# A change to a kernel

A Trainium2 kernel in raw Bass. Each change is traced through the code before it is run; then its result is given, and at the end why.

## The inputs

From the reference program:

~~~python
D_MODEL = 1024
BATCH = 1
SEQ = 256
DEPTH = 1
CHUNK = 64
WINDOW = 128
WINDOW_CHUNKS = WINDOW // CHUNK
HEAD_DIM = 64
N_Q_HEADS = D_MODEL // HEAD_DIM
N_KV_HEADS = 2
GQA_GROUP = N_Q_HEADS // N_KV_HEADS
ATTN_DIM = N_Q_HEADS * HEAD_DIM
KV_DIM = N_KV_HEADS * HEAD_DIM
POOL_WINDOWS = (2, 4, 8, 16)
N_POOL_GROUPS = len(POOL_WINDOWS)
POOL_DIM = D_MODEL // 2
POOL_GROUP_DIM = POOL_DIM // N_POOL_GROUPS
SPLITS = [ATTN_DIM, ATTN_DIM + KV_DIM, ATTN_DIM + 2 * KV_DIM,
          ATTN_DIM + 2 * KV_DIM + POOL_DIM, ATTN_DIM + 2 * KV_DIM + POOL_DIM + D_MODEL]
IN_DIM = ATTN_DIM + 2 * KV_DIM + POOL_DIM + 2 * D_MODEL
N_EXPERTS = 32
TOP_K = 4
D_FF = D_MODEL
SWIGLU_ALPHA = 1.702
SWIGLU_LIMIT = 7.0
MOE_BLOCK = 256
LN_EPS = 1e-5
DEEPNORM_ALPHA = (2 * DEPTH) ** 0.25
DEEPNORM_BETA = (8 * DEPTH) ** -0.25
NEG_INF = -1e30
kernel_name = "hybrid_swa_sink_pool_moe_deepnorm"
_drawn_inputs = setup_inputs
def setup_inputs(seed: int = 0) -> dict:
    key = jax.random.key(seed)
    ks = jax.random.split(key, 20)
    L, D = DEPTH, D_MODEL
    nrm = lambda k, shape, s: jax.random.normal(k, shape, jnp.float32) * s
    return {
        "x": nrm(ks[0], (BATCH, SEQ, D), 1.0),
        "w_in": nrm(ks[1], (L, D, IN_DIM), D ** -0.5),
        "b_in": nrm(ks[2], (L, IN_DIM), 0.01),
        "sinks": nrm(ks[3], (L, N_Q_HEADS), 0.5),
        "w_o_attn": nrm(ks[4], (L, ATTN_DIM, D), ATTN_DIM ** -0.5),
        "w_pool_mix": nrm(ks[5], (L, N_POOL_GROUPS, POOL_GROUP_DIM, POOL_GROUP_DIM), POOL_GROUP_DIM ** -0.5),
        "pool_scale": 1.0 + nrm(ks[6], (L, POOL_DIM), 0.02),
        "w_o_pool": nrm(ks[7], (L, POOL_DIM, D), POOL_DIM ** -0.5),
        "w_out": nrm(ks[8], (L, D, D), DEEPNORM_BETA * D ** -0.5),
        "ln1_g": 1.0 + nrm(ks[9], (L, D), 0.02),
        "ln1_b": nrm(ks[10], (L, D), 0.02),
        "w_router": nrm(ks[11], (L, D, N_EXPERTS), D ** -0.5),
        "b_router": nrm(ks[12], (L, N_EXPERTS), 0.01),
        "w_gu": nrm(ks[13], (L, N_EXPERTS, D, 2 * D_FF), D ** -0.5),
        "b_gu": nrm(ks[14], (L, N_EXPERTS, 2 * D_FF), 0.01),
        "w_down": nrm(ks[15], (L, N_EXPERTS, D_FF, D), DEEPNORM_BETA * D_FF ** -0.5),
        "b_down": nrm(ks[16], (L, N_EXPERTS, D), 0.01),
        "ln2_g": 1.0 + nrm(ks[17], (L, D), 0.02),
        "ln2_b": nrm(ks[18], (L, D), 0.02),
    }
def setup_inputs(seed=0):
    import zlib
    import numpy as np
    out = dict(_drawn_inputs(seed))
    spreads = {}
    factors = {'b_in': 8.0,
     'sinks': 8.0,
     'pool_scale': 4.711,
     'b_router': 3.417,
     'b_gu': 8.0,
     'b_down': 8.0,
     'ln2_g': 2.872,
     'ln2_b': 2.903}
    for name, (base, spread) in spreads.items():
        noise = np.random.default_rng([zlib.crc32(name.encode()), seed]).standard_normal(out[name].shape)
        drawn = base * np.exp(spread * noise) if base else spread * noise
        out[name] = __import__('jax').numpy.asarray(drawn.astype(out[name].dtype))
    for name, factor in factors.items():
        out[name] = (out[name] * factor).astype(out[name].dtype)
    return out
~~~

## The kernel

This version passes the check below. Parts that the changes do not touch are left out, as marked.

~~~python
from contextlib import ExitStack
import concourse.bass as bass
from concourse import mybir
F32 = mybir.dt.float32
BF16 = mybir.dt.bfloat16
I32 = mybir.dt.int32
U32 = mybir.dt.uint32
ALU = mybir.AluOpType
ACT = mybir.ActivationFunctionType
AX = mybir.AxisListType
P = 128
D = 1024
SEQ = 256
NT = SEQ // P
KD = D // P
CH = 64
HD = 64
NH = D // HD
NKV = 2
NG = 4
PAD = 16
NE = 32
TOPK = 4
F = D
CAP = 64
ROUNDS = SEQ // CAP
SLOTS = 12
GU_CHUNKS = KD
DN_CHUNKS = KD // 2
SLOT = 2 * D
ALPHA = 2 ** 0.25
EPS = 1e-5
NEG = -1e30
SW_ALPHA = 1.702
SW_LIMIT = 7.0
# ... lines 36 to 39 left out
TURNS = (["x0", "x1", "x2", "x3", "k", "v", "rows", "q0", "q1", "q2", "q3", "u0", "u1", "ga0"]
# ... lines 41 to 46 left out
def turn(name):
    t = TURNS.index(name)
    return t % 4, t // 4
def build_layer(nc, x, w_in, b_in, sinks, w_o_attn, w_pool_mix, pool_scale, w_o_pool, w_out, ln1_g, ln1_b,
                w_router, b_router, w_gu, b_gu, w_down, b_down, ln2_g, ln2_b, out):
    ctx = ExitStack()
    with ctx:
        def sb(name, shape, dt=F32):
            return ctx.enter_context(nc.sbuf_tensor(name, shape, dt))
        def sem(name):
            return ctx.enter_context(nc.semaphore(name))
        ring = sb("ring", [P, SLOTS, SLOT])
        xs = sb("xs", [P, NT, D])
# ... lines 60 to 65 left out
        work = sb("work", [P, 2 * NH * P])
        bias3 = sb("bias3", [3 * NE, 3 * D], BF16)
        sel3 = sb("sel3", [3 * NE, NE], BF16)
        one_e = sb("one_e", [3 * NE, 2, CAP], BF16)
        oT = sb("oT", [P, 2 * NG * (PAD + SEQ)])
        ident = sb("ident", [P, P])
        before = sb("before", [P, P], BF16)
# ... lines 73 to 83 left out
        stats = sb("stats", [P, NT, 2, 6])
        mv = sb("mv", [P, NT, 2])
        rstd = sb("rstd", [P, NT, 1])
# ... lines 87 to 97 left out
        most = sb("most", [P, 1])
        most_i = sb("most_i", [P, 1], I32)
        qT = qln[:, :].rearrange("p (m s) -> p m s", m=KD)
        ln_g, ln_b = qln[:, 0:D], qln[:, D:2 * D]
        uT = ur[:, 0:NG * (PAD + SEQ)].rearrange("p (g s) -> p g s", g=NG)
        rT = ur[:, NG * (PAD + SEQ):].rearrange("p (g s) -> p g s", g=NG)
        wmix = small[:, 0:512].rearrange("p (g n) -> p g n", g=NG)
        vs = small[:, 512:1024].rearrange("p (c n) -> p c n", c=4)
        kT = small[:, 1024:1536].rearrange("p (i s) -> p i s", i=NKV)
        bv = small[:, 1536:1664]
        rows = small[0:33, 1664:1792]
        hit, hitg = [work[:, 3584 - i * 512:3840 - i * 512].rearrange("p (t s e) -> p t s e", t=NT, s=TOPK)
                     for i in range(2)]
        sums = [oT[:, i * NG * (PAD + SEQ):(i + 1) * NG * (PAD + SEQ)].rearrange("p (g s) -> p g s", g=NG)
                for i in range(2)]
        o_heads = oT[:, 0:KD * SEQ].rearrange("p (m s) -> p m s", m=KD)
# ... lines 114 to 121 left out
        spreadT = work[:, 3072:3584].rearrange("p (t h q) -> p t h q", t=NT, h=2)
        flat = feat[:, :, :].rearrange("p k s -> p (k s)")
        ye = [flat[:, h * 512:(h + 1) * 512] for h in range(2)]
        pick = work[:, 3840:4096].rearrange("p (t i j) -> p t i j", t=NT, i=2)
        spread = flat[:, 1024:1408].rearrange("p (t i j) -> p t i j", t=NT, i=3)
        annex = ([probs[:, t, :] for t in range(NT)] + [small[:, :], ur[:, 0:SLOT], oT[:, 0:SLOT]]
                 + [gates[:, a, :, :].rearrange("p k s -> p (k s)") for a in range(2)])
        wide = ctx.enter_context(nc.psum_tensor("wide", [P, 4, 512], F32))
        bank = [ctx.enter_context(nc.psum_tensor(f"bank{i}", [P, 512], F32)) for i in range(4)]
        scores = wide[:, :, :].rearrange("p b (h k) -> p (b h) k", k=P)
        gate_ps, up_ps, down_ps, turn_ps = bank
# ... lines 133 to 148 left out
        merged = sem("merged")
        var_ready = sem("var_ready")
        std_ready = sem("std_ready")
        normed = sem("normed")
        ln1_in = sem("ln1_in")
        ln2_in = sem("ln2_in")
        v_moved = sem("v_moved")
# ... lines 156 to 165 left out
        zeros_ready = sem("zeros_ready")
        dve_step = sem("dve_step")
# ... lines 168 to 174 left out
        one_ready = sem("one_ready")
        gathered = sem("gathered")
# ... lines 177 to 188 left out
        spreadT_ready = sem("spreadT_ready")
        down_done = sem("down_done")
        ye_ready = sem("ye_ready")
        moe_done = sem("moe_done")
        out_done = sem("out_done")
        w_in_v = w_in[0].rearrange("(k p) n -> p k n", p=P)
        def slot(i, **kw):
            return ring[:, i, :].rearrange("p (k n) -> p k n", **kw)
        MIX = ([f"q{j}" for j in range(4)] + ["u0", "u1"] + [f"ga{j}" for j in range(4)]
# ... lines 198 to 200 left out
        LAST = {name: {"op": f"yp{2 * int(name[-1]) + 1}", "oa": f"ya{name[-1]}", "wo": "h11"}.get(name[:2], name)
# ... lines 202 to 206 left out
        def _(sp):
# ... lines 208 to 223 left out
            def wait_step(name):
                i, before_ = turn(name)
                sp.wait_ge(bank_full[i], before_ + 1)
# ... lines 227 to 258 left out
            def load_chunk(e, i, dst, got):
                if i < GU_CHUNKS:
                    sp.dma_start(dst, gu_v[e, i]).then_inc(got, 16)
                else:
                    sp.dma_start(dst.rearrange("p (k n) -> p k n", k=2), dn_v[e, i - GU_CHUNKS]).then_inc(got, 16)
            front, rear = range(len(annex)), range(len(annex), SLOTS)
            def load_first(q, e, chunks):
                for i in chunks:
                    sp.wait_ge(slot_free[i], q if i in front else 2 * q)
                    load_chunk(e, i, ring[:, i, :], slot_full[i])
            def load_second(q, e, chunks, fresh=False):
                for i in chunks:
                    if i in front:
                        if not fresh:
                            sp.wait_ge(annex_free[i], q)
                        load_chunk(e, i, annex[i], annex_full[i])
                    else:
                        sp.wait_ge(slot_free[i], 2 * q + 1)
                        load_chunk(e, i, ring[:, i, :], slot_full[i])
# ... lines 278 to 291 left out
            def load_on(q, e):
                load_first(q + 1, e + 2, front)
                load_second(q, e + 1, rear)
                load_second(q + 1, e + 3, front)
                load_first(q + 1, e + 2, rear)
# ... lines 297 to 300 left out
            with sp.Fori(1, NE // 2 - 2) as q:
                load_on(q, 2 * q)
            last = NE // 2 - 1
            load_first(last, NE - 2, front)
            load_second(last - 1, NE - 3, rear)
            load_second(last, NE - 1, range(1))
            load_first(last, NE - 2, rear)
            load_second(last, NE - 1, range(1, len(annex)))
            load_second(last, NE - 1, rear)
            sp.wait_ge(flag_ready, 1)
            over = sp.value_load(most_i[0:1, 0:1], min_val=0, max_val=SEQ)
            with sp.If(over > CAP):
                with sp.Fori(1, ROUNDS) as r:
                    with sp.Fori(0, NE // 2) as m:
                        load_first(r * (NE // 2) + m, 2 * m, range(SLOTS))
                        load_second(r * (NE // 2) + m, 2 * m + 1, range(SLOTS))
            for t in range(NT):
                for half in range(2):
                    sp.wait_ge(normed, 2 * (NT + t) + half + 1)
                    cut = slice(half * 512, (half + 1) * 512)
                    sp.dma_start(out[0, t * P:(t + 1) * P, cut], xs[:, t, cut]).then_inc(out_done, 16)
            sp.wait_ge(out_done, 16 * NT * 2)
        @block.gpsimd
        def _(pool):
            pool.memset(ident[:, :], 0.0).then_inc(consts, 1)
            pool.memset(ones[:, :], 1.0).then_inc(consts, 1)
            pool.memset(sel3[:, :], 0.0).then_inc(consts, 1)
            pool.wait_ge(consts, 3)
            pool.affine_select(out=ident[:, :], in_=ident[:, :], compare_op=ALU.not_equal, fill=1.0, base=0,
                               pattern=[[-1, P]], channel_multiplier=1).then_inc(consts, 1)
            pool.memset(vs[0:CH, 0, :], 0.0).then_inc(consts, 1)
            pool.memset(ur[:, 0:NG * (PAD + SEQ)], 0.0).then_inc(consts, 1)
            pool.memset(oT[:, :], 0.0).then_inc(consts, 1)
            pool.memset(zeros[:, :], 0.0).then_inc(consts, 1)
            pool.affine_select(out=before[:, :], in_=ones[:, :], compare_op=ALU.is_gt, fill=0.0, base=0,
                               pattern=[[1, P]], channel_multiplier=-1).then_inc(consts, 1)
            pool.iota(slot_no[:, :, :], pattern=[[0, 2], [1, CAP]], base=0, channel_multiplier=0,
                      allow_small_or_imprecise_dtypes=True).then_inc(consts, 1)
            pool.iota(inv_n[:, :], pattern=[[1, PAD]], base=1, channel_multiplier=0,
                      allow_small_or_imprecise_dtypes=True).then_inc(consts, 1)
            for i in range(3):
                pool.affine_select(out=sel3[:, :], in_=sel3[:, :], compare_op=ALU.not_equal, fill=1.0,
                                   base=-i * NE, pattern=[[-1, NE]], channel_multiplier=1).then_inc(consts, 1)
                pool.wait_ge(consts, 12 + i)
            pool.wait_ge(bias_in, 6 * 16)
            step = 0
            for i in range(3):
                for j in range(i, 3):
                    rows_ = slice(j * NE, (j + 1) * NE)
                    pool.tensor_copy(bias3[rows_, :], bias_raw[rows_, :]).then_inc(pool_step, 1)
                step += 3 - i
                pool.wait_ge(pool_step, step)
                for j in range(i + 1, 3):
                    rows_ = slice(j * NE, (j + 1) * NE)
                    pool.tensor_tensor(bias_raw[rows_, :], bias_raw[rows_, :], bias3[rows_, :],
                                       ALU.subtract).then_inc(pool_step, 1)
                step += 2 - i
                pool.wait_ge(pool_step, step)
            pool.sem_inc(bias_split, 1)
        CONSTS = 14
        @block.scalar
        def _(act):
            def full(name):
                i, before_ = turn(name)
                act.wait_ge(bank_full[i], before_ + 1)
                return bank[i]
            def free(name):
                return bank_free[turn(name)[0]]
            def turn_x(c):
                t, g = c // 2, c % 2
                ps = full(f"x{c}")
                act.activation(feat[:, 4 * g:4 * g + 4, t * P:(t + 1) * P],
                               ps[:, :].rearrange("p (k s) -> p k s", k=4), ACT.Copy).then_inc(free(f"x{c}"), 1)
# ... lines 374 to 407 left out
            def turn_probs(t):
                for c in (0, 2):
                    name = f"pt{t}{c}"
                    ps = full(name)
                    act.activation(probsT[t][:, 4 * c:4 * c + 4, :],
                                   ps[:, :].rearrange("p (h q) -> p h q", h=4), ACT.Copy).then_inc(free(name), 1)
# ... lines 414 to 421 left out
            def root(i):
                act.wait_ge(var_ready, i + 1)
                act.activation(rstd[:, i % NT, :], rstd[:, i % NT, :], ACT.Sqrt).then_inc(std_ready, 1)
            for t in range(NT):
                root(t)
                for g in range(2):
                    ps = full(f"t{2 * t + g}")
                    act.activation(feat[:, 4 * g:4 * g + 4, t * P:(t + 1) * P],
                                   ps[:, :].rearrange("p (k s) -> p k s", k=4),
                                   ACT.Copy).then_inc(free(f"t{2 * t + g}"), 1)
            act.wait_ge(normed, 2 * NT)
            act.dma_start(ln_g, ln2_g[0].partition_broadcast(P)).then_inc(ln2_in, 16)
            act.dma_start(ln_b, ln2_b[0].partition_broadcast(P)).then_inc(ln2_in, 16)
            act.wait_ge(top_shift, 1)
            act.activation(tex[:, :, :], tex[:, :, :], ACT.Exp).then_inc(top_exp, 1)
            def take_gathered(q):
                act.wait_ge(gathered, q + 1)
                for i, ps in enumerate((turn_ps, down_ps)):
                    ins = act.activation(xg[:, 4 * i:4 * i + 4, :, :],
                                         ps[:, :].rearrange("p (k i j) -> p k i j", k=4, i=2), ACT.Copy)
                ins.then_inc(xg_ready, 1)
            def take_sigmoid(n):
                act.wait_ge(gate_clamped, n + 1)
                act.activation(sig, gate_c, ACT.Sigmoid, scale=SW_ALPHA).then_inc(sig_ready, 1)
            def take_rows(n, i):
                act.wait_ge(down_done, n + 1)
                for h in range(2):
                    part = slice(CAP * (h ^ i), CAP * (h ^ i) + CAP)
                    ins = act.activation(ye[h][part, :], down_ps[part, :], ACT.Copy)
                ins.then_inc(ye_ready, 1)
            def pair(q, more=True):
                take_sigmoid(2 * q)
                take_rows(2 * q, 0)
                take_sigmoid(2 * q + 1)
                if more:
                    take_gathered(q + 1)
                act.wait_ge(spread_turned, q + 1)
                act.activation(spreadT, gate_ps[:, :].rearrange("p (t h q) -> p t h q", t=NT, h=2),
                               ACT.Copy).then_inc(spreadT_ready, 1)
                take_rows(2 * q + 1, 1)
# ... lines 462 to 477 left out
        def _(pe):
            pe.wait_ge(consts, 4)
            def take(name):
                i, before_ = turn(name)
                if before_:
                    pe.wait_ge(bank_free[i], before_)
                return bank[i]
            def full(name):
                return bank_full[turn(name)[0]]
# ... lines 487 to 512 left out
            def project(name, weight, rhs, ks):
                ps = take(name)
                for i in range(2):
                    for k in range(ks):
                        mm = pe.matmul(ps[:, i * SEQ:(i + 1) * SEQ], weight(k, i), rhs(k),
                                       start=(k == 0), stop=(k == ks - 1))
                mm.then_inc(full(name), 1)
            def from_x(name):
                s = MIX.index(name) % SLOTS
                pe.wait_ge(mix_in[name], 16)
                project(name, lambda k, i: slot(s, k=KD)[:, k, i * P:(i + 1) * P], lambda k: xT[:, k, :], KD)
# ... lines 524 to 642 left out
                pe.wait_ge(bank_free[turn(name)[0]], turn(name)[1] + 1)
            for ps in (down_ps, turn_ps):
                pe.matmul(ps[:, :], zeros[:, 0:P], zeros[:, :], start=True, stop=False, skip_group_check=True)
            def gather_first(t):
                for k in range(KD):
                    mm = pe.matmul((turn_ps, down_ps)[k // 4][:, (k % 4) * P:(k % 4 + 1) * P],
                                   xs[:, t, k * P:(k + 1) * P], pick[:, t, :, :],
                                   start=False, stop=(t == NT - 1), skip_group_check=True)
                return mm
            gather_first(0)
            pe.wait_ge(chosen_ready, 2)
            ps = take("rank1")
            pe.matmul(ps[:, 0:NE], ones[:, :], chosen[:, 0, :], start=True, stop=False)
            pe.matmul(ps[:, 0:NE], before[:, :], chosen[:, 1, :], start=False, stop=True)
            pe.matmul(ps[:, NE:2 * NE], ones[:, :], chosen[:, 0, :], start=True, stop=False)
            pe.matmul(ps[:, NE:2 * NE], ones[:, :], chosen[:, 1, :], start=False,
                      stop=True).then_inc(full("rank1"), 1)
            pe.wait_ge(pick_ready, 1)
            gather_first(1).then_inc(gathered, 1)
            def gather(q):
                pe.wait_ge(pick_ready, q + 1)
                for k in range(KD):
                    for t in range(NT):
                        mm = pe.matmul((turn_ps, down_ps)[k // 4][:, (k % 4) * P:(k % 4 + 1) * P],
                                       xs[:, t, k * P:(k + 1) * P], pick[:, t, :, :],
                                       start=(t == 0), stop=(t == NT - 1))
                mm.then_inc(gathered, 1)
            def combine(t, half, stop):
                return pe.matmul(wide[:, 2 * t + half, :], spreadT[:, t, half, :], ye[half],
                                 start=False, stop=stop, skip_group_check=True)
            def gate_up(n, i, spot):
                pieces = [(ps, half, (2 * c + half) * 512) for c, ps in enumerate((gate_ps, up_ps)) for half in range(2)]
                def bias(piece, start):
                    ps, half, col = piece
                    return pe.matmul(ps[half * CAP:(half + 1) * CAP, :], one_e[:, i, :], bias3[:, col:col + 512],
                                     start=start, stop=not start)
                for piece in pieces[:3]:
                    bias(piece, True)
                for k in range(GU_CHUNKS):
                    w, got, count, freed = spot(k)
                    pe.wait_ge(got, count)
                    for j, (ps, half, col) in enumerate(pieces):
                        last = k == GU_CHUNKS - 1
                        mm = pe.matmul(ps[half * CAP:(half + 1) * CAP, :], xg[:, k, i, :], w[:, col:col + 512],
                                       start=(k == 0 and j == 3), stop=(last and j < 3))
                        if last and j == 1:
                            mm.then_inc(gate_done, 1)
                    mm.then_inc(freed, 1)
                bias(pieces[3], False).then_inc(up_done, 1)
            def turn_act(n):
                pe.wait_ge(act_ready, n + 1)
                for f in range(4):
                    mm = pe.transpose(turn_ps[:, f * P:(f + 1) * P], up_c[:, f * P:(f + 1) * P], ident[:, :])
                mm.then_inc(act_turned, 1)
            def down(n, i, spot):
                pe.wait_ge(actT_ready, n + 1)
                pe.wait_ge(ye_ready, n + 1)
                def bias(half, start):
                    part = CAP * (half ^ i)
                    return pe.matmul(down_ps[part:part + CAP, :], one_e[:, i, :],
                                     bias3[:, 2 * D + half * 512:2 * D + (half + 1) * 512],
                                     start=start, stop=not start)
                bias(0, True)
                for k in range(KD):
                    w, got, count, freed = spot(GU_CHUNKS + k // 2)
                    if k % 2 == 0:
                        pe.wait_ge(got, count)
                    for half in range(2):
                        part = CAP * (half ^ i)
                        mm = pe.matmul(down_ps[part:part + CAP, :], actT[:, k % 4, k // 4, :],
                                       w[:, (k % 2) * D + half * 512:(k % 2) * D + (half + 1) * 512],
                                       start=(k == 0 and half == 1), stop=(k == KD - 1 and half == 0))
                    if k % 2:
                        mm.then_inc(freed, 1)
                bias(1, False).then_inc(down_done, 1)
            def first_spot(q):
                return lambda c: (ring[:, c, :], slot_full[c], 16 * (q + 1 if c < len(annex) else 2 * q + 1),
                                  slot_free[c])
            def second_spot(q):
                return lambda c: ((annex[c], annex_full[c], 16 * (q + 1), annex_free[c]) if c < len(annex) else
                                  (ring[:, c, :], slot_full[c], 16 * (2 * q + 2), slot_free[c]))
            def pair(q, more=True):
                n = 2 * q
                first, second = first_spot(q), second_spot(q)
                pe.wait_ge(xg_ready, q + 1)
                pe.wait_ge(spreadT_ready, q + 1)
                pe.wait_ge(one_ready, q + 1)
                gate_up(n, 0, first)
                pe.wait_ge(ye_ready, n + 1)
                for t in range(NT):
                    for half in range(2):
                        mm = combine(t, half, False)
                mm.then_inc(combined, 1)
                turn_act(n)
                down(n, 0, first)
                gate_up(n + 1, 1, second)
                if more:
                    pe.wait_ge(ye_ready, n + 2)
                    gather(q + 1)
                    pe.wait_ge(xg_ready, q + 2)
                turn_act(n + 1)
                pe.wait_ge(spread_ready, q + 1)
                for t in range(NT):
                    for h in range(2):
                        mm = pe.transpose(gate_ps[:, (2 * t + h) * P:(2 * t + h + 1) * P],
                                          spread[:, t, h:h + 2, :].rearrange("p i j -> p (i j)"), ident[:, :])
                mm.then_inc(spread_turned, 1)
                down(n + 1, 1, second)
# ... lines 751 to 755 left out
            over = pe.value_load(most_i[0:1, 0:1], min_val=0, max_val=SEQ)
            with pe.If(over > CAP):
                pe.wait_ge(ye_ready, NE + 1)
                gather(NE // 2)
                with pe.Fori(NE // 2, ROUNDS * NE // 2 - 1) as q:
                    pair(q)
                pair(ROUNDS * NE // 2 - 1, more=False)
                pe.wait_ge(ye_ready, ROUNDS * NE + 1)
            pe.wait_ge(ye_ready, NE + 1)
            for t in range(NT):
                for half in range(2):
                    combine(t, half, True).then_inc(moe_done, 1)
        @block.vector
        def _(dve):
            done = [0]
            def then(ins):
                done[0] += 1
                ins.then_inc(dve_step, 1)
                dve.wait_ge(dve_step, done[0])
            def full(name):
                i, before_ = turn(name)
                dve.wait_ge(bank_full[i], before_ + 1)
                return bank[i]
            def free(name):
                return bank_free[turn(name)[0]]
# ... lines 781 to 857 left out
            def turn_probs(t):
                for c in (1, 3):
                    name = f"pt{t}{c}"
                    ps = full(name)
                    dve.tensor_copy(probsT[t][:, 4 * c:4 * c + 4, :],
                                    ps[:, :].rearrange("p (h q) -> p h q", h=4)).then_inc(free(name), 1)
            def take_attended(t):
                for half in range(2):
                    c = 2 * t + half
                    name = f"o{t}{half}"
                    ps = full(name)
                    dve.tensor_copy(o_heads[:, :, c * CH:(c + 1) * CH],
                                    ps[:, :].rearrange("p (m q) -> p m q", m=KD)).then_inc(free(name), 1)
# ... lines 871 to 873 left out
            for a, branch in ((1, "yp"), (0, "ya")):
                for j in range(4):
# ... lines 876 to 880 left out
                    dve.tensor_tensor(g, g, ps[:, :].rearrange("p (i s) -> p i s", i=2),
                                      ALU.mult).then_inc(free(name), 1)
                    if a == 0:
                        dve.wait_ge(free(name), turn(name)[1] + 1)
                        dve.tensor_tensor(feat[:, 2 * j:2 * j + 2, :], g, gates[:, 1, 2 * j:2 * j + 2, :],
                                          ALU.add).then_inc(merged, 1)
            def layer_norm(t, i, parts, vectors_in):
                for half in range(2):
                    z = xs[:, t, half * 512:(half + 1) * 512]
                    ps, freed = parts(half)
                    ins = dve.scalar_tensor_tensor(out=z, in0=z, scalar=ALPHA, in1=ps, op0=ALU.mult, op1=ALU.add)
                    then(ins)
                    if freed is not None:
                        dve.sem_inc(freed, 1)
                    then(dve.bn_stats(stats[:, t, half, :], z))
                then(dve.bn_aggr(mv[:, t, :], stats[:, t, :, :]))
                dve.tensor_scalar(rstd[:, t, :], mv[:, t, 1:2], EPS, None, ALU.add).then_inc(var_ready, 1)
                z = xs[:, t, :]
                dve.wait_ge(vectors_in, 32)
                then(dve.scalar_tensor_tensor(out=z, in0=z, scalar=mv[:, t, 0:1], in1=ln_g, op0=ALU.subtract,
                                              op1=ALU.mult))
                dve.wait_ge(std_ready, i + 1)
                then(dve.reciprocal(rstd[:, t, :], rstd[:, t, :]))
                for half in range(2):
                    cut = slice(half * 512, (half + 1) * 512)
                    dve.scalar_tensor_tensor(out=z[:, cut], in0=z[:, cut], scalar=rstd[:, t, :], in1=ln_b[:, cut],
                                             op0=ALU.mult, op1=ALU.add).then_inc(normed, 1)
            for t in range(NT):
                layer_norm(t, t, lambda half: (full(f"h{t}{half}")[:, :], free(f"h{t}{half}")), ln1_in)
            dve.wait_ge(late_in, 3 * 16)
            expert_no = slot_no[:, 0, 0:NE]
            def choose(t):
                ps = full(f"logits{t}")
                dve.tensor_tensor(logit[:, t, :], ps[:, 0:NE], br_b[:, :], ALU.add).then_inc(free(f"logits{t}"), 1)
                dve.wait_ge(free(f"logits{t}"), turn(f"logits{t}")[1] + 1)
                then(dve.max(top[:, t, :], logit[:, t, :]))
                then(dve.max_index(topi[:, t, :], top[:, t, :], logit[:, t, :]))
                then(dve.tensor_copy(topf[:, t, :], topi[:, t, 0:TOPK]))
                then(dve.tensor_tensor(hit[:, t, :, :], expert_no.unsqueeze(1).to_broadcast([P, TOPK, NE]),
                                       topf[:, t, :].unsqueeze(2).to_broadcast([P, TOPK, NE]), ALU.is_equal))
                then(dve.tensor_reduce(rank1[:, t, :], hit[:, t, :, :].rearrange("p s e -> p e s"), AX.X, ALU.add))
                dve.tensor_copy(chosen[:, t, :], rank1[:, t, :]).then_inc(chosen_ready, 1)
            def pick_tile(q, t):
                for i in range(2):
                    ins = dve.tensor_scalar(pick[:, t, i, :], slot_no[:, 0, :],
                                            rank_n[:, t, bass.ds(2 * q + i, 1)], None, ALU.is_equal)
                return ins
            def place(t, ranks):
                then(dve.scalar_tensor_tensor(out=rank1[:, t, :], in0=ranks, scalar=1.0, in1=rank1[:, t, :],
                                              op0=ALU.add, op1=ALU.mult))
                then(dve.tensor_scalar(rank_n[:, t, 0:NE], rank1[:, t, :], 1.0, None, ALU.subtract))
            choose(0)
            dve.wait_ge(rank0_done, 1)
            place(0, rank0_ps)
            pick_tile(0, 0).then_inc(pick_first, 1)
            choose(1)
            ps = full("rank1")
            place(1, ps[:, 0:NE])
            pick_tile(0, 1).then_inc(pick_ready, 1)
            dve.tensor_tensor(tex[:, :, :], top[:, :, 0:TOPK], top[:, :, 0:1].to_broadcast([P, NT, TOPK]),
                              ALU.subtract).then_inc(top_shift, 1)
            def pick_pair(q):
                for t in range(NT):
                    ins = pick_tile(q, t)
                ins.then_inc(pick_ready, 1)
            then(dve.tensor_reduce(most[:, :], ps[:, NE:2 * NE], AX.X, ALU.max))
            dve.tensor_copy(most_i[:, :], most[:, :]).then_inc(flag_ready, 1)
            then(dve.memset(rank_n[:, :, ROUNDS * NE:], -1.0))
            for r in range(1, ROUNDS):
# ... lines 950 to 959 left out
            then(dve.tensor_reduce(gate1[:, :, :], hitg.rearrange("p t s e -> p t e s"), AX.X, ALU.add))
            for r in range(ROUNDS):
                then(dve.tensor_copy(gate_n[:, :, r * NE:(r + 1) * NE], gate1[:, :, :]))
            for h in range(2):
                dve.memset(ye[h], 0.0).then_inc(zeros_ready, 1)
            dve.memset(spreadT, 0.0).then_inc(zeros_ready, 1)
            dve.wait_ge(zeros_ready, 3)
            dve.sem_inc(ye_ready, 1)
            dve.sem_inc(spreadT_ready, 1)
            def swiglu(n):
                dve.wait_ge(gate_done, n + 1)
                dve.tensor_scalar(gate_c, gate_ps[:, :], SW_LIMIT, None, ALU.min).then_inc(gate_clamped, 1)
                dve.wait_ge(up_done, n + 1)
                dve.tensor_scalar(up_c, up_ps[:, :], -SW_LIMIT, SW_LIMIT, ALU.max, ALU.min).then_inc(up_clamped, 1)
                dve.wait_ge(gate_clamped, n + 1)
                dve.wait_ge(up_clamped, n + 1)
                dve.scalar_tensor_tensor(out=up_c, in0=up_c, scalar=1.0, in1=gate_c, op0=ALU.add,
                                         op1=ALU.mult).then_inc(gated, 1)
                dve.wait_ge(gated, n + 1)
                dve.wait_ge(sig_ready, n + 1)
                dve.tensor_tensor(up_c, up_c, sig, ALU.mult).then_inc(act_ready, 1)
                dve.wait_ge(act_turned, n + 1)
                dve.tensor_copy(actT, turn_ps[:, :].rearrange("p (f h j) -> p f h j", f=4, h=2)).then_inc(actT_ready, 1)
            def pair(q, e, starting=False):
                if not starting:
                    dve.wait_ge(down_done, 2 * q)
                for i in range(2):
                    ins = dve.tensor_copy(one_e[:, i, :], sel3[:, bass.ds(e + i, 1)].to_broadcast([3 * NE, CAP]))
                ins.then_inc(one_ready, 1)
                dve.wait_ge(gathered, q + 1)
                pick_pair(q + 1)
                if not starting:
                    dve.wait_ge(spread_turned, q)
                for t in range(NT):
                    for i in range(2):
                        ins = dve.tensor_scalar(spread[:, t, i::2, :], slot_no[:, 0:2 - i, :],
                                                rank_n[:, t, bass.ds(2 * q + i, 1)],
                                                gate_n[:, t, bass.ds(2 * q + i, 1)], ALU.is_equal, ALU.mult)
                ins.then_inc(spread_ready, 1)
                swiglu(2 * q)
                swiglu(2 * q + 1)
            pair(0, 0, starting=True)
            with dve.Fori(1, NE // 2) as q:
                pair(q, 2 * q)
# ... lines 1004 to 1006 left out
                with dve.Fori(1, ROUNDS) as r:
                    with dve.Fori(0, NE // 2) as m:
                        pair(r * (NE // 2) + m, 2 * m)
            def moe_sum(t, half):
                dve.wait_ge(moe_done, 2 * t + half + 1)
                return wide[:, 2 * t + half, :], None
            for t in range(NT):
                layer_norm(t, NT + t, lambda half: moe_sum(t, half), ln2_in)
INS = ["x", "w_in", "b_in", "sinks", "w_o_attn", "w_pool_mix", "pool_scale", "w_o_pool", "w_out", "ln1_g", "ln1_b",
       "w_router", "b_router", "w_gu", "b_gu", "w_down", "b_down", "ln2_g", "ln2_b"]
def kernel(**inputs):
    import numpy as np
    import concourse.bacc as bacc
    from concourse.bass_utils import run_bass_kernel_spmd
    nc = bacc.Bacc("TRN2", target_bir_lowering=False, num_devices=1)
    arrays, args = {}, []
    for name in INS:
        a = np.ascontiguousarray(inputs[name])
        arrays[f"in_{name}_dram"] = a
        args.append(nc.dram_tensor(f"in_{name}_dram", a.shape, mybir.dt.from_np(a.dtype), kind="ExternalInput").ap())
    args.append(nc.dram_tensor("out_dram", (1, SEQ, D), F32, kind="ExternalOutput").ap())
    build_layer(nc, *args)
    r = run_bass_kernel_spmd(nc, [arrays], core_ids=[0])
    return r.results[0]["out_dram"]
~~~

## The check

Each version is built for the chip and then run in the instruction-level simulator with its race detector on. The run must end, and the outputs must be finite and agree with the reference within bounds. A version can fail by a data race, a semaphore race, a deadlock, NaN or inf, wrong values, a read of memory that it has not written, or a refusal by the build. The simulator fills memory that was never written with NaN and refuses most reads of bytes that still belong to an earlier tile. The race detector takes semaphore waits and drains, with what follows from them, as order. Queue order serves between TensorE's matmuls and transposes, except in the row-tile case below; on another engine it does not order a compute instruction's write after an earlier compute instruction's read, whatever the distance. It also counts as data races, when nothing orders them, two engines on one PSUM bank and 32-partition quadrant, reads included; two matmuls from different row tiles of one tiling mode into one bank and quadrant; and two Pool instructions in which different Q7 cores both read or both write the same 16 partitions, the cores being counted from each operand's start partition. A wait on an engine's compute instruction covers its earlier compute instructions. Most reads of SBUF or PSUM bytes last written under another tensor's name are refused, padding included.

## Change 1, to the kernel above

~~~diff
--- before.py
+++ after.py
@@ -98,6 +98,7 @@
         most = sb("most", [P, 1])
         most_i = sb("most_i", [P, 1], I32)
         qT = qln[:, :].rearrange("p (m s) -> p m s", m=KD)
+        halves = (slice(0, 512), slice(512, D))
         ln_g, ln_b = qln[:, 0:D], qln[:, D:2 * D]
         uT = ur[:, 0:NG * (PAD + SEQ)].rearrange("p (g s) -> p g s", g=NG)
         rT = ur[:, NG * (PAD + SEQ):].rearrange("p (g s) -> p g s", g=NG)
@@ -106,8 +107,6 @@
         kT = small[:, 1024:1536].rearrange("p (i s) -> p i s", i=NKV)
         bv = small[:, 1536:1664]
         rows = small[0:33, 1664:1792]
-        hit, hitg = [work[:, 3584 - i * 512:3840 - i * 512].rearrange("p (t s e) -> p t s e", t=NT, s=TOPK)
-                     for i in range(2)]
         sums = [oT[:, i * NG * (PAD + SEQ):(i + 1) * NG * (PAD + SEQ)].rearrange("p (g s) -> p g s", g=NG)
                 for i in range(2)]
         o_heads = oT[:, 0:KD * SEQ].rearrange("p (m s) -> p m s", m=KD)
@@ -124,6 +123,8 @@
         ye = [flat[:, h * 512:(h + 1) * 512] for h in range(2)]
         pick = work[:, 3840:4096].rearrange("p (t i j) -> p t i j", t=NT, i=2)
         spread = flat[:, 1024:1408].rearrange("p (t i j) -> p t i j", t=NT, i=3)
+        hit, hitg = [a.rearrange("p (t s e) -> p t s e", t=NT, s=TOPK)
+                     for a in (work[:, 3584:3840], flat[:, 1408:1664])]
         annex = ([probs[:, t, :] for t in range(NT)] + [small[:, :], ur[:, 0:SLOT], oT[:, 0:SLOT]]
                  + [gates[:, a, :, :].rearrange("p k s -> p (k s)") for a in range(2)])
         wide = ctx.enter_context(nc.psum_tensor("wide", [P, 4, 512], F32))
@@ -149,6 +150,9 @@
         merged = sem("merged")
         var_ready = sem("var_ready")
         std_ready = sem("std_ready")
+        scale_ready = sem("scale_ready")
+        pool_normed = sem("pool_normed")
+        centered = sem("centered")
         normed = sem("normed")
         ln1_in = sem("ln1_in")
         ln2_in = sem("ln2_in")
@@ -189,6 +193,7 @@
         spreadT_ready = sem("spreadT_ready")
         down_done = sem("down_done")
         ye_ready = sem("ye_ready")
+        ye2_ready = sem("ye2_ready")
         moe_done = sem("moe_done")
         out_done = sem("out_done")
         w_in_v = w_in[0].rearrange("(k p) n -> p k n", p=P)
@@ -301,11 +306,13 @@
             with sp.Fori(1, NE // 2 - 2) as q:
                 load_on(q, 2 * q)
             last = NE // 2 - 1
-            load_first(last, NE - 2, front)
-            load_second(last - 1, NE - 3, rear)
-            load_second(last, NE - 1, range(1))
+            load_second(last - 1, NE - 3, rear[:1])
+            load_first(last, NE - 2, front[:3])
+            load_second(last - 1, NE - 3, rear[1:])
+            load_first(last, NE - 2, front[3:])
+            load_second(last, NE - 1, front[:1])
             load_first(last, NE - 2, rear)
-            load_second(last, NE - 1, range(1, len(annex)))
+            load_second(last, NE - 1, front[1:])
             load_second(last, NE - 1, rear)
             sp.wait_ge(flag_ready, 1)
             over = sp.value_load(most_i[0:1, 0:1], min_val=0, max_val=SEQ)
@@ -314,11 +321,10 @@
                     with sp.Fori(0, NE // 2) as m:
                         load_first(r * (NE // 2) + m, 2 * m, range(SLOTS))
                         load_second(r * (NE // 2) + m, 2 * m + 1, range(SLOTS))
-            for t in range(NT):
-                for half in range(2):
-                    sp.wait_ge(normed, 2 * (NT + t) + half + 1)
-                    cut = slice(half * 512, (half + 1) * 512)
-                    sp.dma_start(out[0, t * P:(t + 1) * P, cut], xs[:, t, cut]).then_inc(out_done, 16)
+            for t, cut, done, count in ((0, halves[0], pool_normed, 1), (0, halves[1], pool_normed, 2),
+                                        (1, halves[0], normed, 2 * NT + 1), (1, halves[1], pool_normed, 3)):
+                sp.wait_ge(done, count)
+                sp.dma_start(out[0, t * P:(t + 1) * P, cut], xs[:, t, cut]).then_inc(out_done, 16)
             sp.wait_ge(out_done, 16 * NT * 2)
         @block.gpsimd
         def _(pool):
@@ -357,6 +363,19 @@
                 step += 2 - i
                 pool.wait_ge(pool_step, step)
             pool.sem_inc(bias_split, 1)
+            pool.wait_ge(ln2_in, 2 * 16)
+            left = 0
+            for t, cuts in ((0, halves), (1, halves[1:])):
+                pool.wait_ge(var_ready, NT + t + 1)
+                for cut in cuts:
+                    pool.scalar_tensor_tensor(out=xs[:, t, cut], in0=xs[:, t, cut], scalar=mv[:, t, 0:1],
+                                              in1=ln_g[:, cut], op0=ALU.subtract, op1=ALU.mult).then_inc(centered, 1)
+                left += len(cuts)
+                pool.wait_ge(centered, left)
+                pool.wait_ge(scale_ready, t + 1)
+                for cut in cuts:
+                    pool.scalar_tensor_tensor(out=xs[:, t, cut], in0=xs[:, t, cut], scalar=rstd[:, t, :],
+                                              in1=ln_b[:, cut], op0=ALU.mult, op1=ALU.add).then_inc(pool_normed, 1)
         CONSTS = 14
         @block.scalar
         def _(act):
@@ -435,8 +454,8 @@
             act.wait_ge(top_shift, 1)
             act.activation(tex[:, :, :], tex[:, :, :], ACT.Exp).then_inc(top_exp, 1)
             def take_gathered(q):
-                act.wait_ge(gathered, q + 1)
                 for i, ps in enumerate((turn_ps, down_ps)):
+                    act.wait_ge(gathered, 2 * q + i + 1)
                     ins = act.activation(xg[:, 4 * i:4 * i + 4, :, :],
                                          ps[:, :].rearrange("p (k i j) -> p k i j", k=4, i=2), ACT.Copy)
                 ins.then_inc(xg_ready, 1)
@@ -445,10 +464,8 @@
                 act.activation(sig, gate_c, ACT.Sigmoid, scale=SW_ALPHA).then_inc(sig_ready, 1)
             def take_rows(n, i):
                 act.wait_ge(down_done, n + 1)
-                for h in range(2):
-                    part = slice(CAP * (h ^ i), CAP * (h ^ i) + CAP)
-                    ins = act.activation(ye[h][part, :], down_ps[part, :], ACT.Copy)
-                ins.then_inc(ye_ready, 1)
+                part = slice(CAP * i, CAP * i + CAP)
+                act.activation(ye[0][part, :], down_ps[part, :], ACT.Copy).then_inc(ye_ready, 1)
             def pair(q, more=True):
                 take_sigmoid(2 * q)
                 take_rows(2 * q, 0)
@@ -643,13 +660,14 @@
                 pe.wait_ge(bank_free[turn(name)[0]], turn(name)[1] + 1)
             for ps in (down_ps, turn_ps):
                 pe.matmul(ps[:, :], zeros[:, 0:P], zeros[:, :], start=True, stop=False, skip_group_check=True)
-            def gather_first(t):
-                for k in range(KD):
+            def gather_first(t, ks):
+                for k in ks:
                     mm = pe.matmul((turn_ps, down_ps)[k // 4][:, (k % 4) * P:(k % 4 + 1) * P],
                                    xs[:, t, k * P:(k + 1) * P], pick[:, t, :, :],
                                    start=False, stop=(t == NT - 1), skip_group_check=True)
-                return mm
-            gather_first(0)
+                    if t == NT - 1 and k % 4 == 3:
+                        mm.then_inc(gathered, 1)
+            gather_first(0, range(KD // 2))
             pe.wait_ge(chosen_ready, 2)
             ps = take("rank1")
             pe.matmul(ps[:, 0:NE], ones[:, :], chosen[:, 0, :], start=True, stop=False)
@@ -657,8 +675,9 @@
             pe.matmul(ps[:, NE:2 * NE], ones[:, :], chosen[:, 0, :], start=True, stop=False)
             pe.matmul(ps[:, NE:2 * NE], ones[:, :], chosen[:, 1, :], start=False,
                       stop=True).then_inc(full("rank1"), 1)
+            gather_first(0, range(KD // 2, KD))
             pe.wait_ge(pick_ready, 1)
-            gather_first(1).then_inc(gathered, 1)
+            gather_first(1, range(KD))
             def gather(q):
                 pe.wait_ge(pick_ready, q + 1)
                 for k in range(KD):
@@ -666,7 +685,8 @@
                         mm = pe.matmul((turn_ps, down_ps)[k // 4][:, (k % 4) * P:(k % 4 + 1) * P],
                                        xs[:, t, k * P:(k + 1) * P], pick[:, t, :, :],
                                        start=(t == 0), stop=(t == NT - 1))
-                mm.then_inc(gathered, 1)
+                    if k % 4 == 3:
+                        mm.then_inc(gathered, 1)
             def combine(t, half, stop):
                 return pe.matmul(wide[:, 2 * t + half, :], spreadT[:, t, half, :], ye[half],
                                  start=False, stop=stop, skip_group_check=True)
@@ -697,6 +717,7 @@
             def down(n, i, spot):
                 pe.wait_ge(actT_ready, n + 1)
                 pe.wait_ge(ye_ready, n + 1)
+                pe.wait_ge(ye2_ready, n + 1)
                 def bias(half, start):
                     part = CAP * (half ^ i)
                     return pe.matmul(down_ps[part:part + CAP, :], one_e[:, i, :],
@@ -729,6 +750,7 @@
                 pe.wait_ge(one_ready, q + 1)
                 gate_up(n, 0, first)
                 pe.wait_ge(ye_ready, n + 1)
+                pe.wait_ge(ye2_ready, n + 1)
                 for t in range(NT):
                     for half in range(2):
                         mm = combine(t, half, False)
@@ -738,6 +760,7 @@
                 gate_up(n + 1, 1, second)
                 if more:
                     pe.wait_ge(ye_ready, n + 2)
+                    pe.wait_ge(ye2_ready, n + 2)
                     gather(q + 1)
                     pe.wait_ge(xg_ready, q + 2)
                 turn_act(n + 1)
@@ -756,12 +779,15 @@
             over = pe.value_load(most_i[0:1, 0:1], min_val=0, max_val=SEQ)
             with pe.If(over > CAP):
                 pe.wait_ge(ye_ready, NE + 1)
+                pe.wait_ge(ye2_ready, NE + 1)
                 gather(NE // 2)
                 with pe.Fori(NE // 2, ROUNDS * NE // 2 - 1) as q:
                     pair(q)
                 pair(ROUNDS * NE // 2 - 1, more=False)
                 pe.wait_ge(ye_ready, ROUNDS * NE + 1)
+                pe.wait_ge(ye2_ready, ROUNDS * NE + 1)
             pe.wait_ge(ye_ready, NE + 1)
+            pe.wait_ge(ye2_ready, NE + 1)
             for t in range(NT):
                 for half in range(2):
                     combine(t, half, True).then_inc(moe_done, 1)
@@ -884,29 +910,32 @@
                         dve.wait_ge(free(name), turn(name)[1] + 1)
                         dve.tensor_tensor(feat[:, 2 * j:2 * j + 2, :], g, gates[:, 1, 2 * j:2 * j + 2, :],
                                           ALU.add).then_inc(merged, 1)
-            def layer_norm(t, i, parts, vectors_in):
-                for half in range(2):
-                    z = xs[:, t, half * 512:(half + 1) * 512]
-                    ps, freed = parts(half)
-                    ins = dve.scalar_tensor_tensor(out=z, in0=z, scalar=ALPHA, in1=ps, op0=ALU.mult, op1=ALU.add)
-                    then(ins)
-                    if freed is not None:
-                        dve.sem_inc(freed, 1)
-                    then(dve.bn_stats(stats[:, t, half, :], z))
+            def moments(t, half, part):
+                z = xs[:, t, half * 512:(half + 1) * 512]
+                then(dve.scalar_tensor_tensor(out=z, in0=z, scalar=ALPHA, in1=part, op0=ALU.mult, op1=ALU.add))
+                then(dve.bn_stats(stats[:, t, half, :], z))
+            def variance(t):
                 then(dve.bn_aggr(mv[:, t, :], stats[:, t, :, :]))
                 dve.tensor_scalar(rstd[:, t, :], mv[:, t, 1:2], EPS, None, ALU.add).then_inc(var_ready, 1)
-                z = xs[:, t, :]
-                dve.wait_ge(vectors_in, 32)
-                then(dve.scalar_tensor_tensor(out=z, in0=z, scalar=mv[:, t, 0:1], in1=ln_g, op0=ALU.subtract,
-                                              op1=ALU.mult))
+            def center(t, cut):
+                then(dve.scalar_tensor_tensor(out=xs[:, t, cut], in0=xs[:, t, cut], scalar=mv[:, t, 0:1],
+                                              in1=ln_g[:, cut], op0=ALU.subtract, op1=ALU.mult))
+            def invert(i):
                 dve.wait_ge(std_ready, i + 1)
-                then(dve.reciprocal(rstd[:, t, :], rstd[:, t, :]))
+                then(dve.reciprocal(rstd[:, i % NT, :], rstd[:, i % NT, :]))
+            def scale(t, cut):
+                dve.scalar_tensor_tensor(out=xs[:, t, cut], in0=xs[:, t, cut], scalar=rstd[:, t, :], in1=ln_b[:, cut],
+                                         op0=ALU.mult, op1=ALU.add).then_inc(normed, 1)
+            for t in range(NT):
                 for half in range(2):
-                    cut = slice(half * 512, (half + 1) * 512)
-                    dve.scalar_tensor_tensor(out=z[:, cut], in0=z[:, cut], scalar=rstd[:, t, :], in1=ln_b[:, cut],
-                                             op0=ALU.mult, op1=ALU.add).then_inc(normed, 1)
-            for t in range(NT):
-                layer_norm(t, t, lambda half: (full(f"h{t}{half}")[:, :], free(f"h{t}{half}")), ln1_in)
+                    moments(t, half, full(f"h{t}{half}")[:, :])
+                    dve.sem_inc(free(f"h{t}{half}"), 1)
+                variance(t)
+                dve.wait_ge(ln1_in, 2 * 16)
+                center(t, slice(0, D))
+                invert(t)
+                for half in halves:
+                    scale(t, half)
             dve.wait_ge(late_in, 3 * 16)
             expert_no = slot_no[:, 0, 0:NE]
             def choose(t):
@@ -929,11 +958,23 @@
                 then(dve.scalar_tensor_tensor(out=rank1[:, t, :], in0=ranks, scalar=1.0, in1=rank1[:, t, :],
                                               op0=ALU.add, op1=ALU.mult))
                 then(dve.tensor_scalar(rank_n[:, t, 0:NE], rank1[:, t, :], 1.0, None, ALU.subtract))
+            def choose_one(e):
+                for i in range(2):
+                    ins = dve.tensor_copy(one_e[:, i, :], sel3[:, bass.ds(e + i, 1)].to_broadcast([3 * NE, CAP]))
+                ins.then_inc(one_ready, 1)
             choose(0)
             dve.wait_ge(rank0_done, 1)
             place(0, rank0_ps)
             pick_tile(0, 0).then_inc(pick_first, 1)
+            choose_one(0)
             choose(1)
+            for h in range(2):
+                dve.memset(ye[h], 0.0).then_inc(zeros_ready, 1)
+            dve.memset(spreadT, 0.0).then_inc(zeros_ready, 1)
+            dve.wait_ge(zeros_ready, 3)
+            dve.sem_inc(ye_ready, 1)
+            dve.sem_inc(ye2_ready, 1)
+            dve.sem_inc(spreadT_ready, 1)
             ps = full("rank1")
             place(1, ps[:, 0:NE])
             pick_tile(0, 1).then_inc(pick_ready, 1)
@@ -960,12 +1001,6 @@
             then(dve.tensor_reduce(gate1[:, :, :], hitg.rearrange("p t s e -> p t e s"), AX.X, ALU.add))
             for r in range(ROUNDS):
                 then(dve.tensor_copy(gate_n[:, :, r * NE:(r + 1) * NE], gate1[:, :, :]))
-            for h in range(2):
-                dve.memset(ye[h], 0.0).then_inc(zeros_ready, 1)
-            dve.memset(spreadT, 0.0).then_inc(zeros_ready, 1)
-            dve.wait_ge(zeros_ready, 3)
-            dve.sem_inc(ye_ready, 1)
-            dve.sem_inc(spreadT_ready, 1)
             def swiglu(n):
                 dve.wait_ge(gate_done, n + 1)
                 dve.tensor_scalar(gate_c, gate_ps[:, :], SW_LIMIT, None, ALU.min).then_inc(gate_clamped, 1)
@@ -983,10 +1018,8 @@
             def pair(q, e, starting=False):
                 if not starting:
                     dve.wait_ge(down_done, 2 * q)
-                for i in range(2):
-                    ins = dve.tensor_copy(one_e[:, i, :], sel3[:, bass.ds(e + i, 1)].to_broadcast([3 * NE, CAP]))
-                ins.then_inc(one_ready, 1)
-                dve.wait_ge(gathered, q + 1)
+                    choose_one(e)
+                dve.wait_ge(gathered, 2 * q + 2)
                 pick_pair(q + 1)
                 if not starting:
                     dve.wait_ge(spread_turned, q)
@@ -996,8 +1029,11 @@
                                                 rank_n[:, t, bass.ds(2 * q + i, 1)],
                                                 gate_n[:, t, bass.ds(2 * q + i, 1)], ALU.is_equal, ALU.mult)
                 ins.then_inc(spread_ready, 1)
-                swiglu(2 * q)
-                swiglu(2 * q + 1)
+                for i in range(2):
+                    swiglu(2 * q + i)
+                    dve.wait_ge(down_done, 2 * q + i + 1)
+                    part = slice(CAP * (1 - i), CAP * (1 - i) + CAP)
+                    dve.tensor_copy(ye[1][part, :], down_ps[part, :]).then_inc(ye2_ready, 1)
             pair(0, 0, starting=True)
             with dve.Fori(1, NE // 2) as q:
                 pair(q, 2 * q)
@@ -1007,11 +1043,19 @@
                 with dve.Fori(1, ROUNDS) as r:
                     with dve.Fori(0, NE // 2) as m:
                         pair(r * (NE // 2) + m, 2 * m)
-            def moe_sum(t, half):
-                dve.wait_ge(moe_done, 2 * t + half + 1)
-                return wide[:, 2 * t + half, :], None
             for t in range(NT):
-                layer_norm(t, NT + t, lambda half: moe_sum(t, half), ln2_in)
+                for half in range(2):
+                    dve.wait_ge(moe_done, 2 * t + half + 1)
+                    moments(t, half, wide[:, 2 * t + half, :])
+                    if (t, half) == (1, 0):
+                        invert(NT)
+                        dve.sem_inc(scale_ready, 1)
+                variance(t)
+            dve.wait_ge(ln2_in, 2 * 16)
+            center(1, halves[0])
+            invert(NT + 1)
+            dve.sem_inc(scale_ready, 1)
+            scale(1, halves[0])
 INS = ["x", "w_in", "b_in", "sinks", "w_o_attn", "w_pool_mix", "pool_scale", "w_o_pool", "w_out", "ln1_g", "ln1_b",
        "w_router", "b_router", "w_gu", "b_gu", "w_down", "b_down", "ln2_g", "ln2_b"]
 def kernel(**inputs):
~~~

### Trace

**Step 1. The hunks in order.**
- `halves` names the two 512-column cuts.
- `hit` stays at `work[:, 3584:3840]`. `hitg` leaves `work[:, 3072:3328]` for `flat[:, 1408:1664]`, inside `feat`.
- New semaphores: `scale_ready`, `pool_normed`, `centered`, `ye2_ready`.
- SP: the last weight loads are reordered, and the output DMAs wait on `pool_normed` or `normed`.
- Pool: second layer norm for tile 0 and for half 1 of tile 1.
- ACT: `take_gathered` waits per bank, and `take_rows` copies only `ye[0]`.
- PE: `gather_first` is split around rank1, `gathered` rises twice per gather, and `ye2_ready` waits are added.
- DVE: `layer_norm` is split into pieces, `choose_one(0)` and the `ye`/`spreadT` memsets move earlier, and `ye[1]` is copied here.

**Step 2. Does the new `hitg` overlap anything live?** `feat` has 8 × 256 = 2048 columns. `ye` takes 0 to 1023, `spread` 1024 to 1407, `hitg` 1408 to 1663 (2·4·32 = 256). The last of the earlier readers of `feat` are the router matmuls, and `choose(1)` waits for `full("logits1")` before `hitg` is written. The lines for `xg`, `gate_c`, `up_c`, `sig`, `actT` are left out, but `xg` needs 1024 columns and cannot fit into the 640 beyond 1408. The printed lines show no overlap.

**Step 3. Early memsets.** `ye` covers `feat` columns 0 to 1023 and the memset follows `choose(1)`, so both logits groups have completed in PE order. `spreadT` is `work[:, 3072:3584]`; the old `hitg` lay in it, and its move makes the early zeroing survive. `hit` starts at 3584, so it is not cleared. `dve.wait_ge(zeros_ready, 3)` precedes the three increments. The first `combine` reads zeros in both operands.

**Step 4. Is `sel3` ready for `choose_one(0)`?** Pool completes it at `consts` 14. The DVE's wait on `consts` is in left-out lines. `choose(0)` already reads `slot_no`, a product of the same Pool sequence, and the wait value is unseen. `CONSTS = 14` is named for such a wait. Nothing printed contradicts it. `one_e` has no reader before `one_ready` 1, and for q ≥ 1 `choose_one(e)` still follows `dve.wait_ge(down_done, 2 * q)`.

**Step 5. Split gather counts.** `gather_first(1, range(KD))` increments at k=3 and k=7, giving 1 and 2. `gather(1)` gives 3 and 4; `gather(15)` gives 31 and 32. ACT waits `2 * q + i + 1`: 1 then 2, 3 then 4, 31 then 32. The DVE waits 2, 4, 32 before `pick_pair(q + 1)`, so `pick` is not overwritten early. After k=3 PE writes only `down_ps` while ACT reads `turn_ps`, a different bank. `xg` is overwritten after the first increment, which follows `gate_up(n + 1)` in PE order; the Trainium skill's TensorE page says matmuls complete in program order.

**Step 6. Does rank1 between the two parts of gather for tile 0 clear bits?** Earlier all of `gather_first(0)` came before rank1's `start=True`. A rank1 bank shared with `turn_ps` or `down_ps` would then have cleared the bits of the partial sums in that version. Placing k=4..7 later gives no new clearing: the zero matmuls still set the bits first, and `take("rank1")` is unchanged.

**Step 7. Split row copy.** `down` puts half h of expert i at partition 64·(h^i). i=0: half 0 at 0, half 1 at 64. ACT copies part 0 into `ye[0]`, the DVE part `CAP * (1 - i)` = 64 into `ye[1]`. i=1: ACT takes 64, the DVE takes 0. This matches `spread[:, t, h:h + 2, :]`, where h=1 gives expert 1 then expert 0. Do two readers of one bank collide? Partitions 0–63 are quadrants 0 and 1, 64–127 are 2 and 3. The skill's PSUM page says different quadrants of one bank may be accessed together, so no conflict arises.

**Step 8. `ye2_ready` counts.** The initial value is 1, then one per expert. PE `down(n)` waits n+1, so expert n−1 has been taken. `gather(q + 1)` waits 2q+2, reached after expert 2q; at q=14 it is 30. After the main loop the value is 33 = NE+1. With overflow, the highest wait is ROUNDS·NE+1 = 129, and the DVE supplies 128+1. A later write of `ye[1]` waits for `down_done`, after the `combine` that reads it.

**Step 9. Can the new DVE wait lock?** At q=0 the DVE has given `spread_ready` 1 and `pick_ready` 2 before `swiglu(0)`. It then waits `down_done` 1. PE needs `actT_ready` 1, already given by swiglu, so it arrives. PE then runs `gate_up(1)`, waits for `ye_ready` and `ye2_ready` 2, gathers, and ACT reads after its sigmoid for expert 1. That sigmoid needs `gate_clamped` from `swiglu(1)`, which the DVE reaches after its copy. `down(1)` then needs `actT_ready` 2. Trips 7 and 15 keep the same order; trip 15 does no gather.

**Step 10. SP reordering.** `annex` has 7 entries, so front is 0–6 and rear 7–11. Slicing a range gives a range. `load_second(14, 29, rear[:1])` waits `slot_free[7]` ≥ 29, met by expert 28, all of whose chunks the loop loaded. `front[:3]`, `rear[1:]` and `front[3:]` likewise need only expert 28. `load_second(15, 31, front[:1])` needs `annex_free[0]` ≥ 15 from expert 29, loaded by then. `load_first(15, 30, rear)` needs 30, also from expert 29. Every chunk is loaded once.

**Step 11. First layer norm.** `moments` keeps `then` on both instructions, `variance` waits on `bn_aggr`, `center` waits, and `invert(t)` waits `std_ready` t+1. Four `scale` calls give `normed` 4, what ACT awaits before reloading `ln_g`.

**Step 12. Second layer norm on two engines.** Pool waits `ln2_in` 32 and `var_ready` 3. That increment follows awaited writes of `xs[:, 0]` and `mv[:, 0]`. Both centred halves give `centered` 2, awaited before scaling; tile 1 gives 3. The DVE runs `invert(NT)` after `std_ready` 3, then raises `scale_ready`; Pool waits 1. For tile 1 the waits are `var_ready` 4 and `scale_ready` 2. Pool writes columns 512–1023, the DVE 0–511, so they do not meet. ACT's final `root` calls are left out; they already had to supply `std_ready` 3 and 4. PE's reads of `xs` end before `moe_done`, which the DVE awaits before the first write.

**Step 13. Pool operands.** All are in SBUF, start at partition 0 and have [P,1] fp32 scalars, so each core keeps its own 16 partitions. PSUM is never touched by Pool. The Trainium skill does not say whether `scalar_tensor_tensor` is built for GpSimd, so some doubt remains.

**Step 14. Outputs.** SP waits `pool_normed` 1, 2, then `normed` 5 (4+1), then `pool_normed` 3. Each names the writer of its cut. The total of 64 on `out_done` is unchanged.

**Step 15. Weighing.** No count, bank or region is found to break. The riskiest new access is the DVE's read of `down_ps` beside ACT's; it closes by disjoint quadrants and by `pe.wait_ge(ye2_ready, n + 2)` before the next gather. The residual doubts are the unseen `consts` wait and Pool's support of the operation. The forecast is a pass.

Verdict before the run: it passes the check (chance of passing: 83 in 100).

### Result

The version was refused by the build.

~~~text
ValueError: I-656: Engine Pool is invalid for TensorScalarPtr instruction. Must be DVE. A scalar_tensor_tensor runs only on the Vector engine (DVE), and the compiler refuses the program. Use nc.vector.scalar_tensor_tensor
  line 1072, in kernel: build_layer(nc, *args)
  line 329, in build_layer: @block.gpsimd
  line 371, in _: pool.scalar_tensor_tensor(out=xs[:, t, cut], in0=xs[:, t, cut], scalar=mv[:, t, 0:1],
~~~

## Trying a fix

Step 13 left open whether GpSimd builds `scalar_tensor_tensor`; I-656 refuses it at `pool.scalar_tensor_tensor(out=xs[:, t, cut], ...)`, line 371. The second Pool call, with `rstd`, has the same slip. Each needs two awaited `tensor_tensor` passes. Separately, early `one_ready` frees `gate_up` before `most` is read; `flag_ready` restores that.

~~~diff
--- before.py
+++ after.py
@@ -369,12 +369,20 @@
                 pool.wait_ge(var_ready, NT + t + 1)
                 for cut in cuts:
-                    pool.scalar_tensor_tensor(out=xs[:, t, cut], in0=xs[:, t, cut], scalar=mv[:, t, 0:1],
-                                              in1=ln_g[:, cut], op0=ALU.subtract, op1=ALU.mult).then_inc(centered, 1)
+                    pool.tensor_tensor(xs[:, t, cut], xs[:, t, cut], mv[:, t, 0:1].to_broadcast([P, 512]),
+                                       ALU.subtract).then_inc(centered, 1)
+                left += len(cuts)
+                pool.wait_ge(centered, left)
+                for cut in cuts:
+                    pool.tensor_tensor(xs[:, t, cut], xs[:, t, cut], ln_g[:, cut], ALU.mult).then_inc(centered, 1)
                 left += len(cuts)
                 pool.wait_ge(centered, left)
                 pool.wait_ge(scale_ready, t + 1)
                 for cut in cuts:
-                    pool.scalar_tensor_tensor(out=xs[:, t, cut], in0=xs[:, t, cut], scalar=rstd[:, t, :],
-                                              in1=ln_b[:, cut], op0=ALU.mult, op1=ALU.add).then_inc(pool_normed, 1)
+                    pool.tensor_tensor(xs[:, t, cut], xs[:, t, cut], rstd[:, t, :].to_broadcast([P, 512]),
+                                       ALU.mult).then_inc(centered, 1)
+                left += len(cuts)
+                pool.wait_ge(centered, left)
+                for cut in cuts:
+                    pool.tensor_tensor(xs[:, t, cut], xs[:, t, cut], ln_b[:, cut], ALU.add).then_inc(pool_normed, 1)
         CONSTS = 14
         @block.scalar
@@ -679,4 +687,5 @@
             pe.wait_ge(pick_ready, 1)
             gather_first(1, range(KD))
+            pe.wait_ge(flag_ready, 1)
             def gather(q):
                 pe.wait_ge(pick_ready, q + 1)
~~~

Pool already builds `tensor_tensor` here, and every operand is in SBUF from partition 0. `centered` reaches 2, 4, 6 for tile 0 and 7, 8, 9 for tile 1, each awaited; `pool_normed` still ends at 3. The DVE raises `flag_ready` without a further PE wait, so the added wait cannot lock. The risks are the stepless broadcast operand on Pool and some other fault that the refused build hid. A pass is likely. Chance of passing: 85 in 100.

The patched version passed the check.

The run confirms that the build accepts `pool.tensor_tensor` with a broadcast [P, 1] operand and that the check passes; the patched version was not run on a chip. The patch cures the refusal and keeps Pool's share. "two awaited": on Pool, three of the four passes per cut are awaited. The `flag_ready` wait was not tested alone, rests on a guess at the bank of `rank1` and may give up an overlap.

## Why change 1 failed

The rule that decides the case comes from the builder's message: a `scalar_tensor_tensor` is built for the DVE alone, whatever its operands. Before the change every printed call of it stood under `dve`, and this kept the kernel clear of the rule. The refusal comes while `build_layer` traces the Pool body, so no wait, count or address plays a part in it.

The trace in hindsight. Step 13 stopped short. It tested memory, start partition and scalar shape, and left the engine itself as a residual doubt. Step 15 then named the DVE read of `down_ps` as the riskiest access and forecast a pass. What was assumed is that legal operands make a legal instruction.

The printed code gave a warning: in the printed lines before the change, Pool issued only `memset`, `affine_select`, `iota`, `tensor_copy` and `tensor_tensor` as compute. The fused form was new to that engine. That warning raises the risk; the refusal itself follows only from the builder's rule.

The trace also did not ask what the later `one_ready` and `spreadT_ready` had ordered. PE waits for both before `gate_up`, and before the change the first increment of each came after the DVE's reduction of `ps[:, NE:2 * NE]` into `most`; both now come earlier. Whether this left `gate_up` free to overwrite that bank turns on left-out lines, and no run tested it, since the refused version was never simulated and the patched version carries the `flag_ready` wait.

The counts of `gathered` and `ye2_ready`, the slot counts and the partition halves in steps 5, 7, 8 and 10 hold, and the patched version keeps those lines and passed with them.

To carry over. When a change moves work to another engine, check first that the engine accepts each instruction as such, apart from its operands. A `scalar_tensor_tensor` on Pool is refused by the build, while the patched version's Pool `tensor_tensor` calls, two of the four passes with a [P, 1] value broadcast along the row, are accepted. Under this check, an in-place pass on Pool that reads what the pass before it wrote needs a wait or an explicit drain between the two; one wait may cover both cuts.
